# A change to a kernel

A Trainium2 kernel in raw Bass. Each change is traced through the code before it is run; then its result is given, and at the end why.

## The inputs

From the reference program:

~~~python
D_MODEL = 1024
BATCH = 1
SEQ = 512
DEPTH = 2
EPS = 1e-6
D_FF = -(-8 * D_MODEL // (3 * 256)) * 256
POOL_WINDOWS = (2, 4, 8, 16)
POOL_WIDTH = D_MODEL // 2
POOL_GROUP = POOL_WIDTH // len(POOL_WINDOWS)
HGRN_HEADS = 4
HGRN_DK = 128
HGRN_DV = (D_MODEL // 2) // HGRN_HEADS
HGRN_CHUNK = 64
HGRN_KW = HGRN_HEADS * HGRN_DK
HGRN_VW = HGRN_HEADS * HGRN_DV
HYB_IN = POOL_WIDTH + 2 * HGRN_KW + 2 * HGRN_VW
HYB_OUT = POOL_WIDTH + HGRN_VW
DIL_GROUPS = ((128, 1), (512, 4), (2048, 16))
ATT_HEADS_PER_GROUP = 8
ATT_HEAD_DIM = 64
ATT_GROUP_WIDTH = ATT_HEADS_PER_GROUP * ATT_HEAD_DIM
N_ATT_HEADS = len(DIL_GROUPS) * ATT_HEADS_PER_GROUP
ATT_QKV = 3 * len(DIL_GROUPS) * ATT_GROUP_WIDTH
ATT_OUT = ATT_GROUP_WIDTH
REL_BUCKETS = 32
REL_MAX_DIST = 2048
N_HYB = (DEPTH + 1) // 2
N_ATT = DEPTH // 2
PLE_DIM = 256
Q_BLOCK = 128
RNN_WIDTH = 512
RNN_BLOCKS = 8
CONV_WIDTH = 4
LRU_C = 8.0
DSA_HEADS = 8
DSA_HEAD_DIM = 64
IDX_HEADS = 4
IDX_DIM = 64
DSA_TOPK_MAX = 256
def setup_inputs(seed=0):
    out = dict(first_inputs(seed))
    for name, value in second_inputs(seed + 1).items():
        if name != "x":
            out[name + "_2"] = value
    return out
def setup_inputs(seed=0):
    import zlib
    import numpy as np
    out = dict(_drawn_inputs(seed))
    spreads = {}
    factors = {'hy_conv_b_2': 7.761,
     'hy_ga_b_2': 8.0,
     'hy_gx_b_2': 8.0,
     'mla_q_norm_2': 8.0,
     'mla_kv_norm_2': 8.0}
    for name, (base, spread) in spreads.items():
        noise = np.random.default_rng([zlib.crc32(name.encode()), seed]).standard_normal(out[name].shape)
        drawn = base * np.exp(spread * noise) if base else spread * noise
        out[name] = __import__('jax').numpy.asarray(drawn.astype(out[name].dtype))
    for name, factor in factors.items():
        out[name] = (out[name] * factor).astype(out[name].dtype)
    return out
~~~

## The kernel

This version passes the check below. Parts that the changes do not touch are left out, as marked.

~~~python
from contextlib import ExitStack
import numpy as np
import concourse.bass as bass
from concourse import mybir
F32 = mybir.dt.float32
F32R = mybir.dt.float32r
ACT = mybir.ActivationFunctionType
ALU = mybir.AluOpType
AX_X = mybir.AxisListType.X
P = 128
T = 512
TT = T // P
D = 1024
DC = D // P
# ... lines 15 to 19 left out
LEVELS = (64, 32, 16, 8, 4, 2, 1)
# ... lines 21 to 52 left out
def _vec_columns():
    at = 0
    for name, n in (("c", DC), ("ada_b", 96), ("norm_pre", 4 * DC), ("norm_post", 4 * DC), ("pool_scale", 4),
                    ("out_norm", 1), ("conv_w", 16), ("conv_b", 4), ("ga_b", 4), ("gx_b", 4), ("lam", 4),
                    ("ln1_g", 16), ("ln1_b", 16), ("ln2_g", 16), ("ln2_b", 16), ("q_norm", 4), ("kv_norm", 2), ("poolw", 4 * P),
# ... lines 58 to 64 left out
    at = 0
# ... lines 66 to 108 left out
class Counts:
    def __init__(self):
        self.v = {}
    def up(self, sem, by=1):
        e, o = self.v.get(id(sem), (0, 0))
        self.v[id(sem)] = (e, o + by)
        return e + (o + by)
    def at(self, sem):
        e, o = self.v.get(id(sem), (0, 0))
        return e + o
    def loop(self, eng, rounds, per):
        return Loop(self, eng, rounds, per)
class Loop:
    def __init__(self, counts, eng, rounds, per):
        self.c, self.eng, self.rounds, self.per = counts, eng, rounds, per
    def __enter__(self):
        self.start = {q: self.c.at(q) for q in self.per}
        self.cm = self.eng.Fori(0, self.rounds)
        i = self.cm.__enter__()
        for q, by in self.per.items():
            self.c.v[id(q)] = (i * by + self.start[q], 0)
        self.others = {k: v for k, v in self.c.v.items() if k not in [id(q) for q in self.per]}
        return i
    def __exit__(self, *e):
# ... lines 133 to 135 left out
        for q, by in self.per.items():
            assert self.c.v[id(q)][1] == by, (q, self.c.v[id(q)][1], by)
            self.c.v[id(q)] = (0, self.start[q] + by * self.rounds)
        assert {k: v for k, v in self.c.v.items() if k not in [id(q) for q in self.per]} == self.others
        return r
def program(nc, a, out, stop):
    with ExitStack() as ctx:
# ... lines 143 to 154 left out
        hhi = sb("hhi", [P, DC, T], F32R)
        hlo = sb("hlo", [P, DC, T], F32R)
# ... lines 157 to 163 left out
        mods = sb("mods", [P, 4, 24])
        small = sb("small", [P, 48])
        sq = sb("sq", [P, 2, T])
        tmp = sb("tmp", [P, 2, T])
        rstd = sb("rstd", [P, T])
        acc_first, acc = (q.rearrange("p (a n) -> p a n", a=2) for q in (tmp[:, 0, :], rstd[:, :]))
# ... lines 170 to 178 left out
        def vec(name, i=0, n=1):
            at, _ = VEC[name]
            return vecs[:, at + i:at + i + n]
# ... lines 182 to 187 left out
        def hin(c):
            return hhi[:, c, :], hlo[:, c, :]
        zq = sb("zq", [P, 4, T], F32, sc0)
        zg = sb("zg", [P, 4, T], F32, sc0 + 8192)
        zb = sb("zb", [P, 4, T], F32, sc1)
        zk = sb("zk", [P, 4, T], F32, sc1 + 8192)
# ... lines 194 to 196 left out
        zqe = sb("zqe", [P, 2, T], F32, h_at + 4096)
        zke = sb("zke", [P, 2, T], F32, h_at + 8192)
# ... lines 199 to 244 left out
        s.ready = ctx.enter_context(nc.semaphore("ready"))
# ... lines 246 to 254 left out
        s.h_ok = ctx.enter_context(nc.semaphore("h_ok"))
        s.y_ok = ctx.enter_context(nc.semaphore("y_ok"))
        s.sa_ok = ctx.enter_context(nc.semaphore("sa_ok"))
        s.x_ok = ctx.enter_context(nc.semaphore("x_ok"))
        s.dv = ctx.enter_context(nc.semaphore("dv"))
# ... lines 260 to 266 left out
        s.dve_to_pe = ctx.enter_context(nc.semaphore("dve_to_pe"))
# ... lines 268 to 276 left out
        s.pr_ok = ctx.enter_context(nc.semaphore("pr_ok"))
        s.tr_mm = ctx.enter_context(nc.semaphore("tr_mm"))
        s.pt_a = ctx.enter_context(nc.semaphore("pt_a"))
        s.pt_d = ctx.enter_context(nc.semaphore("pt_d"))
        s.pv_mm = ctx.enter_context(nc.semaphore("pv_mm"))
        s.o_ok = ctx.enter_context(nc.semaphore("o_ok"))
        s.ot_mm = ctx.enter_context(nc.semaphore("ot_mm"))
        s.yt_ok = ctx.enter_context(nc.semaphore("yt_ok"))
        s.sa_free = ctx.enter_context(nc.semaphore("sa_free"))
        s.p_in = ctx.enter_context(nc.semaphore("p_in"))
        s.p_ok = ctx.enter_context(nc.semaphore("p_ok"))
# ... lines 288 to 293 stand in the diff
        LB = [ctx.enter_context(nc.psum_tensor(f"lin{i}", [P, T], F32)) for i in range(4)]
        B4, B5, B6, B7 = (ctx.enter_context(nc.psum_tensor(f"bank{i}", [P, T], F32)) for i in range(4, 8))
        scratch = nc.dram_tensor("bias_rows", (3, 8, P, BIAS_PITCH), F32, kind="Internal")
        def heads_pair(hp):
            steps = []
            for j in range(TT):
                for hh in range(2):
                    rows, w = slice(64 * hh, 64 * hh + 64), P * (j + 1)
                    lo = P * max(0, j - 1)
                    seg = [(0, lo, w), (1, 0, w), (2, 0, w)]
                    at, qks, adds, vs = 0, [], [], []
# ... lines 305 to 313 left out
        def sparse_steps():
            steps = []
            for j in range(TT):
                w, moff = P * (j + 1), P * (0, 0, 2, 5)[j]
                for h in range(DSA_H):
                    rows, i = slice(64 * (h % 2), 64 * (h % 2) + 64), len(steps)
# ... lines 320 to 326 left out
        def mla_steps(g):
            steps = []
            for j in range(TT):
                for h in range(4):
                    w, tj, i = P * (j + 1), slice(j * P, (j + 1) * P), len(steps)
# ... lines 332 to 345 left out
        def _(sp):
# ... lines 347 to 373 left out
            sp.wait_ge(s.x_ok, 8 * stop)
# ... lines 375 to 377 left out
        def _(pool):
# ... lines 379 to 383 left out
            nc.gpsimd.memset(small[:, 11:12], 0.0).then_inc(s.ready, 1)
            def low(slot, size):
                pool.wait_ge(s.whi_ok, n.up(s.whi_ok))
                nc.gpsimd.tensor_tensor(wlo[:, slot, 0:size], raw[:, slot, 0:size],
                                        whi[:, slot, 0:size].bitcast(F32), ALU.subtract).then_inc(s.wlo_ok, 1)
# ... lines 389 to 397 left out
        def _(pe):
# ... lines 399 to 426 left out
            def tok_unit(slot, tile0, kc, wid, col0, cols, xs):
                for t in range(TT):
                    bank_free()
                    dst = LB[(tile0 + t) % 4]
                    for c in range(kc):
                        at = c * wid + col0
                        hi, lo = xs(c)
                        tk = slice(t * P, (t + 1) * P)
# ... lines 435 to 437 left out
            def lin(units, xs, chunks=None, after=None):
                _, kc, w = plan[st.u]
                first = None if chunks is None else (chunks, n.at(chunks))
                for j in range(units):
# ... lines 442 to 447 left out
            def lin_loop(units, xs, chunks=None, after=None):
                _, kc, w = plan[st.u]
                step = 4 * P // w
                assert units % step == 0 and step % 2 == 0
# ... lines 452 to 455 left out
                with n.loop(pe, units // step, moved) as i:
# ... lines 457 to 459 left out
                st.u += units
                st.tile += units * (w // P)
# ... lines 462 to 480 left out
            def hgrn_mixer():
                switch(s.ev_a)
                lin(6, hin, s.h_ok, lambda t: ada_sum(t, 2 * t))
                for _ in range(2):
                    pe.wait_ge(s.wlo_ok, n.up(s.wlo_ok))
                    tok_unit(st.u % 2, st.tile, DC, 256, 0, 256, hin)
                    st.u, st.tile = st.u + 1, st.tile + 4
                lin(2, hin)
                for g in range(4):
                    pe.wait_ge(s.dve_to_pe, n.up(s.dve_to_pe))
                    pe.matmul((B4, B5)[g % 2][:, :], vec("poolw", g * P, P), zw[:, g % 2, :], start=True, stop=True)\
                        .then_inc(s.pe_to_dve, 1)
                for h in range(HGRN_H):
                    for l in range(len(LEVELS) + 1):
                        pe.wait_ge(s.dve_to_pe, n.up(s.dve_to_pe))
                        q_, k_ = (zqe[:, l % 2, :], zke[:, l % 2, :]) if l < len(LEVELS) else (zq[:, h, :], zk[:, h, :])
                        for t in range(TT):
                            tk = slice(t * P, (t + 1) * P)
                            mm = pe.matmul((B4, B5)[l % 2][:, tk], k_[:, tk], q_[:, tk], start=True, stop=True)
                        mm.then_inc(s.pe_to_dve, 1)
                    pe.wait_ge(s.dve_to_pe, n.up(s.dve_to_pe))
                    for t in range(TT):
                        tk = slice(t * P, (t + 1) * P)
                        mm = pe.transpose(B7[:, tk], zke[:, 0, tk], ident)
                    mm.then_inc(s.pe_to_act, 1)
                    pe.wait_ge(s.act_to_pe, n.up(s.act_to_pe))
                    hv = slice(h * P, (h + 1) * P)
# ... lines 508 to 510 left out
                    for t in range(TT):
                        tk = slice(t * P, (t + 1) * P)
                        if t == 1:
                            pe.wait_ge(s.dve_to_pe, n.up(s.dve_to_pe))
                        mm = pe.matmul(B6[:, tk], zv[:, t, hv], za[:, t, :], start=True, stop=(t == 0))
                        if t:
                            mm = pe.matmul(B6[:, tk], zs[:, t - 1, :], zqe[:, 1, tk], start=False, stop=True)
# ... lines 518 to 577 left out
            def dilated_mixer():
                switch(s.ev_a)
                for hp in range(4):
                    lin(3, hin, s.h_ok if hp == 0 else None)
                    for cols in (256, 128):
                        pe.wait_ge(s.wlo_ok, n.up(s.wlo_ok))
                        tok_unit(st.u % 2, st.tile, DC, cols, 0, cols, hin)
# ... lines 585 to 593 left out
            def sparse_mixer():
                switch(s.ev_a)
                lin(2, hin, s.h_ok)
                pe.wait_ge(s.wlo_ok, n.up(s.wlo_ok))
                tok_unit(st.u % 2, st.tile, DC, 128, 0, 128, hin)
                st.u, st.tile = st.u + 1, st.tile + 4
                project_in()
                for j in range(1, TT):
                    for h in range(IDX_H):
                        k = (j - 1) * IDX_H + h
                        rows = slice(64 * (h % 2), 64 * (h % 2) + 64)
# ... lines 605 to 609 left out
                lin(6, hin)
                project_in()
                for t in range(4):
                    pe.wait_ge(s.dve_to_pe, n.up(s.dve_to_pe))
                    for k in range(2):
                        mm = pe.matmul((B4, B5)[k][:, :], vec("gates", (4 * k + t) * P, P), rg[:, 0, :],
# ... lines 616 to 621 left out
            def mla_mixer():
                switch(s.ev_a)
                lin(3, hin, s.h_ok)
                lin(1, hin)
# ... lines 626 to 630 left out
                hb = n.at(s.h_ok)
                for g in range(4):
                    fm_unit(st.u % 2, st.tile, 4, 3, hin, (s.h_ok, hb))
                    st.u, st.tile = st.u + 1, st.tile + 3
                    if g == 0:
                        pe.wait_ge(s.h_ok, hb + 6)
                        n.up(s.h_ok, 6)
                    fm_unit(st.u % 2, st.tile, 2, 2, lambda c: hin(4 + c), None, None, 512)
                    tok_unit(st.u % 2, st.tile + 2, 2, 512, 256, 256, lambda c: hin(4 + c))
                    st.u, st.tile = st.u + 1, st.tile + 6
                    project_in()
                    if g == 0:
                        pe.wait_ge(s.dve_to_pe, n.up(s.dve_to_pe))
                    pe.matmul(B6[:, :], con("perm"), qrr, start=True, stop=True).then_inc(s.pe_to_dve, 1)
                    pe.wait_ge(s.dve_to_pe, n.up(s.dve_to_pe))
# ... lines 646 to 648 left out
            def mlp():
                switch(s.ev_a)
                lin_loop(4, hin, s.h_ok)
                switch(s.ev_d)
                lin(2, lambda c: hidden(14 + c), s.p_ok)
                for part in range(2):
                    switch(s.ev_a)
                    lin_loop(8, hin)
# ... lines 657 to 661 left out
            def ffn(sums=None):
                switch(s.ev_d)
                lin_loop(FF_PARTS[0], hin, s.h_ok, sums and sums(0))
# ... lines 665 to 670 left out
                lin_loop(FF_PARTS[1], hin, None, sums and sums(28))
                lin(8, hidden, s.y_ok, sums_after)
            pe.wait_ge(s.ready, 1)
# ... lines 674 to 698 left out
        def _(act):
# ... lines 700 to 710 left out
            def read(units, per, func, dst, width=T, after=None):
                t0 = tile[0]
                for j in range(units):
                    for t in range(per):
                        k = j * per + t
                        act.wait_ge(s.mm, n.up(s.mm))
                        if t == per - 1:
# ... lines 718 to 720 left out
                        if after is not None:
                            after(k)
                tile[0] += units * per
            def squares(src, ready=None):
                for c in range(DC):
                    if ready is not None:
                        act.wait_ge(ready, n.up(ready))
                    if c >= 2:
                        act.wait_ge(s.ss_mm, n.up(s.ss_mm))
                    act.activation(sq[:, c % 2, :], src(c), ACT.Square).then_inc(s.sq_ok, 1)
# ... lines 731 to 739 stand in the diff
                    act.wait_ge(s.mm, n.up(s.mm))
                    if k % per == per - 1:
                        split_next()
                    if k >= 2:
                        act.wait_ge(s.ss_mm, n.up(s.ss_mm))
                    b = LB[(t0 + k) % 4]
                    act.activation(sq[:, k % 2, :], b[:, :], ACT.Square).then_inc(s.sq_ok, 1)
                    act.activation(m[:, k, :], b[:, :], ACT.Copy).then_inc(s.ev_a, 1)
                    n.up(s.ev_a)
                act.wait_ge(s.ss_mm, n.up(s.ss_mm, 2))
# ... lines 750 to 772 left out
            def silu_pair(t0, j):
                act.wait_ge(s.mm, n.up(s.mm))
                act.wait_ge(s.ev_d, n.up(s.ev_d, 2))
                act.activation(tmp[:, j, :], LB[(t0 + 2 * j) % 4][:, :], ACT.Silu).then_inc(s.sa_ok, 1)
                act.wait_ge(s.mm, n.up(s.mm))
            def hgrn_mixer():
# ... lines 779 to 781 left out
                read(2, 2, ACT.Silu, lambda k: zq[:, k, :], after=load_ada)
                read(2, 2, ACT.Silu, lambda k: zg[:, k, :], after=lambda k: load_ada(4 + k))
                read(2, 2, ACT.Copy, lambda k: zk[:, k, :])
                for h in range(HGRN_H):
# ... lines 786 to 788 left out
                    act.activation(tmp[:, h % 2, :], zk[:, h, :], ACT.Abs).then_inc(s.av, 1)
                    act.wait_ge(s.av, n.up(s.av))
                    act.activation(tmp[:, h % 2, :], tmp[:, h % 2, :], ACT.Exp, scale=-1.0).then_inc(s.av, 1)
                    act.wait_ge(s.av, n.up(s.av))
                    act.activation(tmp[:, h % 2, :], tmp[:, h % 2, :], ACT.Ln, bias=one_t).then_inc(s.act_to_dve, 1)
                act.wait_ge(s.dve_to_act, n.up(s.dve_to_act, 2))
                for h in range(HGRN_H):
                    act.activation(zk[:, h, :], zk[:, h, :], ACT.Exp).then_inc(s.act_to_dve, 1)
# ... lines 797 to 799 left out
                for h in range(HGRN_H):
                    for l in range(len(LEVELS) + 2):
# ... lines 802 to 809 left out
                    act.activation(rstd[:, :], B4[:, :], ACT.Sqrt, bias=eps_rms, scale=1.0 / P).then_inc(s.act_to_dve, 1)
# ... lines 811 to 833 left out
            def attention(steps):
# ... lines 835 to 842 left out
                for i in range(len(steps) + 3):
# ... lines 844 to 855 left out
                    if i < len(steps):
                        q = steps[i]
                        act.wait_ge(s.mx_ok, n.up(s.mx_ok))
                        act.activation(q.S[:, i % 2, 0:q.w], q.S[:, i % 2, 0:q.w], ACT.Exp,
                                       bias=mmax[:, i % 2:i % 2 + 1], accum_out=rsum[:, i % 2:i % 2 + 1])\
                            .then_inc(s.pr_ok, 1)
            def load_bias():
                act.wait_ge(s.x_ok, n.at(s.x_ok) + 1)
# ... lines 864 to 872 left out
            def dilated_mixer():
                for hp in range(4):
# ... lines 875 to 885 left out
                        act.wait_ge(s.mm, n.up(s.mm))
                        if k % 4 == 3:
                            split_next()
                        b = LB[(t0 + k) % 4]
                        if k < 4:
                            act.activation(vt[:, 0:2, k, :], b[:, 0:256].rearrange("p (g e) -> p g e", g=2), ACT.Copy)\
                                .then_inc(s.ev_a, 1)
                        else:
                            act.activation(vt[:, 2, k - 4, :], b[:, 0:P], ACT.Copy).then_inc(s.ev_a, 1)
                        n.up(s.ev_a)
                    tile[0] += 8
# ... lines 897 to 903 stand in the diff
                        split_next()
                    act.wait_ge(s.ev_d, n.up(s.ev_d) + 4)
                    if k >= 2:
                        act.wait_ge(s.ss_mm, n.up(s.ss_mm))
                    act.activation(sq[:, k % 2, :], m[:, k, :], ACT.Square).then_inc(s.sq_ok, 1)
                act.wait_ge(s.ss_mm, n.up(s.ss_mm, 2))
                tile[0] += DC
                act.activation(sq[:, 0, :], B5[:, :], ACT.Copy, scale=1.0 / D).then_inc(s.av, 1)
                act.activation(sq[:, 1, :], B5[:, :], ACT.Square, scale=1.0 / D).then_inc(s.act_to_dve, 1)
# ... lines 913 to 918 stand in the diff
                act.activation(small[:, 12:16], vec("lam", 0, 4), ACT.Abs).then_inc(s.av, 1)
                act.wait_ge(s.av, n.up(s.av))
                act.activation(small[:, 12:16], small[:, 12:16], ACT.Exp, scale=-1.0).then_inc(s.act_to_dve, 1)
                for k in range((TT - 1) * IDX_H):
                    act.wait_ge(s.pe_to_act, n.up(s.pe_to_act))
                    if k >= 2:
                        act.wait_ge(s.dve_to_act, n.up(s.dve_to_act))
                    w = P * (k // IDX_H + 2)
                    act.activation(tmp[:, k % 2, 0:w], (B4, B5)[k % 2][:, 0:w], ACT.Relu, scale=1.0 / 16)\
                        .then_inc(s.rl_ok, 1)
                act.wait_ge(s.dve_to_act, n.up(s.dve_to_act, 2))
# ... lines 930 to 932 left out
                for t in range(4):
                    act.wait_ge(s.pe_to_act, n.up(s.pe_to_act))
                    act.activation(rg[:, 1, :], B4[:, :], ACT.Sigmoid, bias=vec("ga_b", t)).then_inc(s.av, 1)
                    act.activation(rg[:, 2, :], B5[:, :], ACT.Sigmoid, bias=vec("gx_b", t)).then_inc(s.act_to_dve, 1)
                    n.up(s.av)
                    act.activation(rg[:, 6, :], yr[:, t, :], ACT.Square).then_inc(s.act_to_dve, 1)
                    act.wait_ge(s.dve_to_act, n.up(s.dve_to_act))
                    act.activation(rg[:, 3, :], rg[:, 1, :], ACT.Exp).then_inc(s.av, 1)
                    act.activation(rg[:, 4, :], rg[:, 1, :], ACT.Tanh, scale=-1.0).then_inc(s.av, 1)
                    act.wait_ge(s.av, n.up(s.av, 2))
                    act.activation(rg[:, 5, :], rg[:, 3, :], ACT.Square).then_inc(s.act_to_dve, 1)
                    act.wait_ge(s.dve_to_act, n.up(s.dve_to_act))
                    act.activation(rg[:, 6, :], rg[:, 6, :], ACT.Tanh, scale=0.7978845608028654).then_inc(s.act_to_dve, 1)
# ... lines 946 to 952 stand in the diff
                read(1, 1, ACT.Copy, lambda k: krr)
                act.wait_ge(s.ev_a, n.at(s.ev_a) + 4)
                for c in range(6):
                    if c >= 2:
                        act.wait_ge(s.ss_mm, n.up(s.ss_mm))
                    act.activation(sq[:, c % 2, :], m[:, c, :], ACT.Square).then_inc(s.sq_ok, 1)
                act.wait_ge(s.ss_mm, n.up(s.ss_mm, 2))
                act.activation(rstd[:, :], B4[:, :], ACT.Sqrt, bias=eps_rms, scale=1.0 / 512).then_inc(s.rms_ok, 1)
                act.activation(sq[:, 0, :], B5[:, :], ACT.Sqrt, bias=eps_rms, scale=1.0 / 256).then_inc(s.rms_ok, 1)
                for g in range(4):
                    t0 = tile[0]
                    for k in range(9):
# ... lines 965 to 967 left out
                        b = LB[(t0 + k) % 4]
                        if k in (0, 1, 3, 4):
                            at = 2 * k if k < 2 else 2 * k - 2
                            act.activation(qk[0:64, at, :], b[0:64, :], ACT.Copy).then_inc(s.av, 1)
                            n.up(s.av)
                            act.activation(qk[0:64, at + 1, :], b[64:P, :], ACT.Copy).then_inc(s.ev_a, 1)
                        elif k == 2:
                            act.activation(qrr, b[:, :], ACT.Copy).then_inc(s.ev_a, 1)
                        else:
                            act.activation(vm[:, k - 5, :], b[:, 0:256], ACT.Copy).then_inc(s.ev_a, 1)
# ... lines 978 to 984 stand in the diff
                for _ in range(2):
                    act.wait_ge(s.mm, n.up(s.mm, 4))
                    split_next()
                tile[0] += 8
                n.up(s.ev_d, 8)
                for part in range(2):
                    t0 = tile[0]
                    rounds = 3
                    def relu_unit(t0, j, last):
                        for t in range(2):
# ... lines 995 to 1000 left out
                            act.activation(tmp[:, t, :], LB[(t0 + 2 * j + t) % 4][:, :], ACT.Relu).then_inc(s.ev_a, 1)
                            n.up(s.ev_a)
                    with n.loop(act, rounds, {s.mm: 4, s.sa_free: 4, s.ev_a: 4, s_raw[0]: 16, s_raw[1]: 16}):
                        for j in range(2):
                            relu_unit(t0, j, False)
                    st.u += 2 * rounds
                    for j in range(2):
                        relu_unit(t0, j, True)
                    tile[0] += 16
                    if part == 0:
                        for _ in range(8):
                            act.wait_ge(s.mm, n.up(s.mm))
# ... lines 1013 to 1037 stand in the diff
            if stop > 5:
                mlp(0)
            if stop > 6:
                mla_mixer()
            if stop > 7:
                mlp(1)
        @block.vector
        def _(v):
            n = Counts()
            tile = [0]
            def chain(ins):
                ins.then_inc(s.dv, 1)
                v.wait_ge(s.dv, n.up(s.dv))
            def split_chunk(src, dst, done):
                hi, lo = dst
                chain(v.tensor_copy(hi, src))
                v.tensor_tensor(lo, src, hi.bitcast(F32), ALU.subtract).then_inc(done, 1)
                n.up(done)
            def recip():
                v.wait_ge(s.rms_ok, n.up(s.rms_ok))
                chain(v.reciprocal(rstd[:, :], rstd[:, :]))
# ... lines 1059 to 1068 stand in the diff
                    b = tmp[:, c % 2, :]
                    chain(v.tensor_tensor(b, m[:, c, :], rstd[:, :], ALU.mult))
                    v.scalar_tensor_tensor(x[:, c, :], b, mods[:, ls, 16 + c:17 + c], x[:, c, :], ALU.mult, ALU.add)\
                        .then_inc(s.x_ok, 1)
                v.wait_ge(s.x_ok, n.up(s.x_ok, 8))
            def ada_products(slot, landed, k, acc=acc):
                v.wait_ge(landed, n.up(landed, 16))
                v.wait_ge(s.ada_mm, n.up(s.ada_mm))
                b = acc[:, k % 2, :]
                chain(v.tensor_scalar(b, slot[:, 0:256], silu_c[:, 0:1], None, ALU.mult))
                for c in range(1, DC):
                    ins = v.scalar_tensor_tensor(b, slot[:, c * 256:c * 256 + 256], silu_c[:, c:c + 1], b,
                                                 ALU.mult, ALU.add)
# ... lines 1082 to 1084 left out
            def modulation(l0, nl):
                v.wait_ge(s.ada_mm, n.at(s.ada_mm) + 2)
                md = mods[:, l0:l0 + nl, :]
                chain(v.tensor_tensor(md, B5[:, 0:24 * nl].rearrange("p (l f) -> p l f", l=nl),
                                      vec("ada_b", 24 * l0, 24 * nl).rearrange("p (l f) -> p l f", l=nl), ALU.add))
                chain(v.scalar_tensor_tensor(md[:, :, 8:16], md[:, :, 8:16], 1.0,
                                             vec("norm_pre", 8 * l0, 8 * nl).rearrange("p (l f) -> p l f", l=nl),
                                             ALU.add, ALU.mult))
                chain(v.tensor_tensor(md[:, :, 16:24], md[:, :, 16:24],
                                      vec("norm_post", 8 * l0, 8 * nl).rearrange("p (l f) -> p l f", l=nl), ALU.mult))
# ... lines 1095 to 1098 left out
            def halves(ap, m_):
                return ap.rearrange("p (b two j) -> p b two j", two=2, j=m_)
            def hgrn_mixer():
# ... lines 1102 to 1105 left out
                for h in range(HGRN_H):
                    v.wait_ge(s.act_to_dve, n.up(s.act_to_dve))
                    b = tmp[:, h % 2, :]
                    chain(v.scalar_tensor_tensor(b, zk[:, h, :], 0.0, b, ALU.min, ALU.subtract))
                    chain(v.tensor_tensor_scan(zb[:, h, :], con("reset"), b, 0.0, ALU.mult, ALU.add))
                    v.tensor_tensor(zk[:, h, :], b, zk[:, h, :], ALU.subtract).then_inc(s.dve_to_act, 1)
                v.wait_ge(s.act_to_dve, n.up(s.act_to_dve, 4))
                v.wait_ge(s.ev_a, n.at(s.ev_a) + 4)
                for g, win in enumerate(POOL_WINDOWS):
                    src, k, w = zu[:, g, :], 1, 0
                    bufs = (tmp[:, 0, :], tmp[:, 1, :])
                    while k < win:
                        dst = bufs[w % 2]
                        v.tensor_copy(dst[:, 0:k], src[:, 0:k]).then_inc(s.dv, 1)
                        n.up(s.dv)
                        chain(v.tensor_tensor(dst[:, k:T], src[:, k:T], src[:, 0:T - k], ALU.add))
                        src, k, w = dst, 2 * k, w + 1
                    if g >= 2:
                        v.wait_ge(s.pe_to_dve, n.up(s.pe_to_dve))
                        chain(v.tensor_scalar(zt[:, :, :].rearrange("p t k -> p (t k)"), (B4, B5)[g % 2][:, :],
                                              vec("pool_scale", g - 2), None, ALU.mult))
                        split_chunk(zt[:, :, :].rearrange("p t k -> p (t k)"), hidden(g - 2), s.y_ok)
                    d = zw[:, g % 2, :]
                    v.tensor_tensor(d[:, 0:16], src[:, 0:16], con("inv", 16 * g, 16), ALU.mult).then_inc(s.dv, 1)
                    n.up(s.dv)
                    chain(v.tensor_scalar(d[:, 16:T], src[:, 16:T], 1.0 / win, None, ALU.mult))
                    v.tensor_tensor(d, d, zu[:, g, :], ALU.subtract).then_inc(s.dve_to_pe, 1)
                    n.up(s.dve_to_pe)
                for g in range(2, 4):
                    v.wait_ge(s.pe_to_dve, n.up(s.pe_to_dve))
                    v.wait_ge(s.y_ok, n.at(s.y_ok))
                    chain(v.tensor_scalar(zt[:, :, :].rearrange("p t k -> p (t k)"), (B4, B5)[g % 2][:, :],
                                          vec("pool_scale", g), None, ALU.mult))
                    split_chunk(zt[:, :, :].rearrange("p t k -> p (t k)"), hidden(g), s.y_ok)
                for h in range(HGRN_H):
                    v.wait_ge(s.y_ok, n.at(s.y_ok))
                    b = zb[:, h, :]
                    L = len(LEVELS)
                    def exponents(l):
                        e = ze[:, l % 2, :]
                        v.wait_ge(s.dve_to_pe, n.at(s.dve_to_pe))
                        if l < L:
                            k = LEVELS[l]
                            bb, ee = halves(b, k), halves(e, k)
                            r = bb[:, :, 0, k - 1:k].broadcast_to([P, T // (2 * k), k])
                            v.tensor_tensor(ee[:, :, 1, :], bb[:, :, 1, :], r, ALU.subtract).then_inc(s.dv, 1)
                            n.up(s.dv)
                            v.tensor_tensor(ee[:, :, 0, :], r, bb[:, :, 0, :], ALU.subtract).then_inc(s.dve_to_act, 1)
                        elif l == L:
                            v.tensor_copy(e, b).then_inc(s.dve_to_act, 1)
                        else:
                            bt, et = (y.rearrange("p (t j) -> p t j", t=TT) for y in (b, e))
                            end = bt[:, :, P - 1:P].broadcast_to([P, TT, P])
                            v.tensor_tensor(et, end, bt, ALU.subtract).then_inc(s.dve_to_act, 1)
                    def collect(l, done=s.dv):
                        v.wait_ge(s.pe_to_dve, n.up(s.pe_to_dve))
                        ps = (B4, B5)[l % 2][:, :].rearrange("p (t j) -> p t j", t=TT)
                        mask = (con("level", l * P, P) if l < L else ident).unsqueeze(1).broadcast_to([P, TT, P])
                        if l == 0:
                            chain(v.tensor_tensor(za[:, :, :], ps, mask, ALU.mult))
                        else:
                            chain(v.tensor_tensor(zt[:, :, :], ps, mask, ALU.mult))
                            v.tensor_tensor(za[:, :, :], za[:, :, :], zt[:, :, :], ALU.add).then_inc(done, 1)
                            v.wait_ge(done, n.up(done))
                    exponents(0)
                    for l in range(L):
# ... lines 1172 to 1180 stand in the diff
                    collect(L - 1)
                    exponents(L + 1)
                    v.wait_ge(s.act_to_dve, n.up(s.act_to_dve))
                    e = ze[:, L % 2, :]
                    collect(L)
                    chain(v.tensor_tensor(zqe[:, 1, :], zq[:, h, :], e, ALU.mult))
                    chain(v.tensor_copy(decay, e.rearrange("p (t j) -> p t j", t=TT)[:, :, P - 1:P]))
                    v.wait_ge(s.act_to_dve, n.up(s.act_to_dve))
                    v.tensor_tensor(zke[:, 0, :], zk[:, h, :], ze[:, (L + 1) % 2, :], ALU.mult).then_inc(s.dve_to_pe, 1)
                    v.wait_ge(s.dve_to_pe, n.up(s.dve_to_pe))
                    v.wait_ge(s.pe_to_dve, n.up(s.pe_to_dve))
                    chain(v.tensor_copy(zs[:, 0, :], B7[:, 0:P]))
                    chain(v.scalar_tensor_tensor(zs[:, 1, :], zs[:, 0, :], decay[:, 1:2], B7[:, P:2 * P],
                                                 ALU.mult, ALU.add))
                    v.scalar_tensor_tensor(zs[:, 2, :], zs[:, 1, :], decay[:, 2:3], B7[:, 2 * P:3 * P],
                                           ALU.mult, ALU.add).then_inc(s.dve_to_pe, 1)
                    n.up(s.dve_to_pe)
                    v.wait_ge(s.act_to_dve, n.up(s.act_to_dve))
                    chain(v.reciprocal(rstd[:, :], rstd[:, :]))
                    chain(v.tensor_tensor(tmp[:, 0, :], B6[:, :], rstd[:, :], ALU.mult))
                    chain(v.scalar_tensor_tensor(tmp[:, 0, :], tmp[:, 0, :], vec("out_norm"), zg[:, h, :],
                                                 ALU.mult, ALU.mult))
                    split_chunk(tmp[:, 0, :], hidden(4 + h), s.y_ok)
                n.up(s.dve_to_act, HGRN_H * (1 + len(LEVELS) + 2))
                skip(8)
            def swiglu_in(size, ada=False):
                t0 = tile[0]
                moved = {s.mm: 4, s.sa_ok: 2, s.dv: 2, s.ev_d: 4}
                if ada:
                    moved.update({s.dv: 2 + 2 * (DC - 1), s.ada_mm: 2, ada_in[0]: 16, ada_in[1]: 16})
                with n.loop(v, size // 2, moved) as i:
                    for j in range(2):
# ... lines 1213 to 1216 left out
                        v.tensor_tensor(sq[:, j, :], tmp[:, j, :], LB[(t0 + 2 * j + 1) % 4][:, :], ALU.mult)\
# ... lines 1218 to 1221 left out
                        v.tensor_tensor(lo, sq[:, j, :], hi.bitcast(F32), ALU.subtract).then_inc(s.y_ok, 1)
                tile[0] += 2 * size
            def ffn(ls, ada=False):
                pre_norm(ls)
# ... lines 1226 to 1233 left out
                for k in range(DC):
                    v.wait_ge(s.mm, n.up(s.mm))
                    v.tensor_tensor(m[:, k, :], m[:, k, :], LB[(tile[0] + k) % 4][:, :], ALU.add)\
# ... lines 1237 to 1239 left out
                post_norm(ls)
# ... lines 1241 to 1246 left out
            def attention(steps):
                group = []
                for i in range(len(steps) + 3):
                    if i < len(steps):
                        q = steps[i]
                        if q.slope is not None:
                            v.scalar_tensor_tensor(bh[:, 0:q.w], q.slope[1], q.slope[0], q.slope[2],
                                                   ALU.mult, ALU.add).then_inc(s.dv, 1)
                            v.wait_ge(s.dv, n.up(s.dv))
                        v.wait_ge(s.sc_mm, n.up(s.sc_mm))
                        for k, (bank, at, w, add, _) in enumerate(q.adds):
                            done = s.sc_rd if k == len(q.adds) - 1 else s.dv
                            src = bank[:, at:at + w] if len(q.adds) < 3 else bank[:, 0:w]
                            if add is None:
                                v.tensor_scalar(q.S[:, i % 2, at:at + w], src, q.scale, None, ALU.mult)\
                                    .then_inc(done, 1)
                            else:
                                v.scalar_tensor_tensor(q.S[:, i % 2, at:at + w], src, q.scale, add,
                                                       ALU.mult, ALU.add).then_inc(done, 1)
# ... lines 1266 to 1270 left out
                    if 2 <= i < len(steps) + 2 and steps[i - 2].last:
# ... lines 1272 to 1274 left out
                        v.wait_ge(s.dv, n.at(s.dv))
# ... lines 1276 to 1280 left out
                    if 1 <= i <= len(steps):
# ... lines 1282 to 1284 left out
                        v.reciprocal(rinv8[:, q.col // 64:q.col // 64 + 1], rsum[:, (i - 1) % 2:(i - 1) % 2 + 1])\
                            .then_inc(s.dv, 1)
                        n.up(s.dv)
# ... lines 1288 to 1295 left out
                    if i >= 3 and steps[i - 3].last:
                        q = steps[i - 3]
                        v.wait_ge(s.yt_ok, n.up(s.yt_ok))
                        if q.j == TT - 1:
                            for k in range(q.nout):
                                split_chunk(q.Y[:, k, :], hidden(q.chunk + k), s.y_ok)
                v.wait_ge(s.y_ok, n.at(s.y_ok))
            def dilated_mixer(ls):
                pre_norm(ls)
# ... lines 1305 to 1309 left out
                post_norm(ls)
            def add_tiles(fresh):
                for k in range(DC):
                    v.wait_ge(s.mm, n.up(s.mm))
                    b = LB[(tile[0] + k) % 4]
                    if fresh:
                        v.scalar_tensor_tensor(m[:, k, :], x[:, k, :], ALPHA, b[:, :], ALU.mult, ALU.add)\
                            .then_inc(s.ev_d, 1)
                    else:
                        chain(v.tensor_tensor(m[:, k, :], m[:, k, :], b[:, :], ALU.add))
                        v.scalar_tensor_tensor(m[:, k, :], x[:, k, :], ALPHA, m[:, k, :], ALU.mult, ALU.add)\
                            .then_inc(s.ev_d, 1)
                    n.up(s.ev_d)
                tile[0] += DC
            def layer_norm(g, b, i, again):
                v.wait_ge(s.act_to_dve, n.up(s.act_to_dve))
                v.scalar_tensor_tensor(rstd[:, :], B4[:, :], 1.0 / D, sq[:, 1, :], ALU.mult, ALU.subtract)\
                    .then_inc(s.dve_to_act, 1)
# ... lines 1328 to 1340 stand in the diff
                chain(v.tensor_scalar(q, e, 2.0, None, ALU.add))
                chain(v.reciprocal(q, q))
                chain(v.tensor_tensor(e, e, q, ALU.mult))
                chain(v.tensor_tensor(q, e, e, ALU.mult))
                chain(v.tensor_scalar(w, q, 1.0 / 15, 1.0 / 13, ALU.mult, ALU.add))
                for k in (11, 9, 7, 5, 3, 1):
                    chain(v.tensor_tensor(w, w, q, ALU.mult))
                    chain(v.tensor_scalar(w, w, 1.0 / k, None, ALU.add))
                chain(v.tensor_tensor(e, e, w, ALU.mult))
                chain(v.tensor_scalar(q, vec("lam", 0, 4), -1.0, 0.0, ALU.mult, ALU.max))
                chain(v.scalar_tensor_tensor(e, e, 2.0, q, ALU.mult, ALU.add))
                chain(v.tensor_scalar(e, e, -8.0, None, ALU.mult))
            def sparse_mixer():
                for c in range(DC):
                    split_chunk(x[:, c, :], hin(c), s.h_ok)
                skip(20)
                log_decay_scale()
                for j in range(1, TT):
                    w, off = P * (j + 1), P * (0, 0, 2, 5)[j]
                    isc = msk[:, off:off + w]
                    for h in range(IDX_H):
                        k = (j - 1) * IDX_H + h
                        v.wait_ge(s.rl_ok, n.up(s.rl_ok))
                        b, wt = tmp[:, k % 2, 0:w], vi[:, j, 64 + h:65 + h]
                        if h == 0:
                            v.tensor_scalar(isc, b, wt, None, ALU.mult).then_inc(s.dve_to_act, 1)
                        else:
                            v.scalar_tensor_tensor(isc, b, wt, isc, ALU.mult, ALU.add).then_inc(s.dve_to_act, 1)
                        n.up(s.dve_to_act)
                        v.wait_ge(s.dve_to_act, n.at(s.dve_to_act))
                for j in range(1, TT):
                    w, off = P * (j + 1), P * (0, 0, 2, 5)[j]
                    isc, diag = msk[:, off:off + w], msk[:, off + w - P:off + w]
                    chain(v.tensor_tensor(diag, diag, con("causal"), ALU.add))
# ... lines 1375 to 1379 left out
                for t in range(4):
                    xc, r_, ig, a_, th, w_, gt, hs = (rg[:, k, :] for k in range(8))
                    cw = lambda k: vec("conv_w", 4 * k + t)
                    chain(v.tensor_scalar(xc, xr[:, t, :], cw(3), vec("conv_b", t), ALU.mult, ALU.add))
                    for k in range(3):
                        d = 3 - k
                        ins = v.scalar_tensor_tensor(xc[:, d:T], xr[:, t, 0:T - d], cw(k), xc[:, d:T],
                                                     ALU.mult, ALU.add)
                        if k < 2:
                            chain(ins)
                    ins.then_inc(s.dve_to_pe, 1)
                    v.wait_ge(s.dve_to_pe, n.up(s.dve_to_pe))
# ... lines 1392 to 1396 left out
                    chain(v.tensor_scalar(gt, gt, 0.044715, 1.0, ALU.mult, ALU.add))
# ... lines 1398 to 1400 left out
                    v.scalar_tensor_tensor(w_, w_, 1.0, th, ALU.add, ALU.mult).then_inc(s.dve_to_act, 1)
                    n.up(s.dve_to_act)
                    v.wait_ge(s.act_to_dve, n.up(s.act_to_dve))
                    chain(v.scalar_tensor_tensor(gt, gt, 1.0, yr[:, t, :], ALU.add, ALU.mult))
                    v.wait_ge(s.act_to_dve, n.up(s.act_to_dve))
                    chain(v.tensor_tensor(w_, w_, ig, ALU.mult))
                    chain(v.tensor_tensor_scan(hs, a_, w_, 0.0, ALU.mult, ALU.add))
                    chain(v.scalar_tensor_tensor(hs, gt, 0.5, hs, ALU.mult, ALU.mult))
                    split_chunk(hs, hidden(t), s.y_ok)
# ... lines 1410 to 1414 left out
                layer_norm("ln1_g", "ln1_b", 0, stop > 5)
            def rotate(first, src):
                v.wait_ge(s.pe_to_dve, n.up(s.pe_to_dve))
                chain(v.tensor_tensor(tmp[:, 0, :], B6[:, :], con("sin"), ALU.mult))
                chain(v.tensor_tensor(tmp[:, 1, :], src, con("cos"), ALU.mult))
                for h in range(4):
                    r = slice(32 * h, 32 * h + 32)
                    ins = v.tensor_tensor(qk[64:96, first + h, :], tmp[r, 0, :], tmp[r, 1, :], ALU.add)
                    if h < 3:
                        chain(ins)
                ins.then_inc(s.dve_to_pe, 1)
                v.wait_ge(s.dve_to_pe, n.up(s.dve_to_pe))
            def mla_mixer():
                skip(7)
                for c in range(6):
                    if c in (0, 4):
                        root = rstd[:, :] if c == 0 else sq[:, 0, :]
                        v.wait_ge(s.rms_ok, n.up(s.rms_ok))
                        chain(v.reciprocal(root, root))
                    gain = vec("q_norm", c) if c < 4 else vec("kv_norm", c - 4)
                    chain(v.scalar_tensor_tensor(tmp[:, c % 2, :], m[:, c, :], gain, root, ALU.mult, ALU.mult))
                    split_chunk(tmp[:, c % 2, :], hin(c), s.h_ok)
                v.wait_ge(s.h_ok, n.at(s.h_ok))
# ... lines 1438 to 1443 left out
                layer_norm("ln1_g", "ln1_b", 1, stop > 7)
            def mlp(i):
                v.wait_ge(s.p_in, n.up(s.p_in, 16))
                for c in range(2):
                    split_chunk(pin[:, c, :], hidden(14 + c), s.p_ok)
# ... lines 1449 to 1456 left out
                for part in range(2):
                    t0 = tile[0]
                    with n.loop(v, 4, {s.mm: 4, s.ev_a: 4, s.dv: 4, s.sa_free: 4}) as r:
                        for t in range(4):
                            n.up(s.mm)
                            v.wait_ge(s.ev_a, n.up(s.ev_a) + 4)
                            v.tensor_tensor(sq[:, t % 2, :], tmp[:, t % 2, :], tmp[:, t % 2, :], ALU.mult)\
# ... lines 1464 to 1467 left out
                            v.tensor_tensor(lo, sq[:, t % 2, :], hi.bitcast(F32), ALU.subtract).then_inc(s.y_ok, 1)
                    n.up(s.y_ok, 16)
                    tile[0] += 16
                    if part == 0:
                        for k in range(8):
                            v.wait_ge(s.mm, n.up(s.mm))
                            v.tensor_tensor(m[:, k, :], m[:, k, :], LB[(tile[0] + k) % 4][:, :], ALU.add)\
# ... lines 1475 to 1478 left out
                layer_norm("ln2_g", "ln2_b", i, i == 0 and stop > 6)
# ... lines 1480 to 1489 left out
            pre_norm(0)
# ... lines 1491 to 1538 left out
        at = lambda kind, g: span(kind * 1536 + g * 512 + hp * P, P)
# ... lines 1540 to 1581 left out
def constants():
    p, f = np.arange(P)[:, None], np.arange(P)[None, :]
    level = []
    for k in LEVELS:
# ... lines 1586 to 1613 left out
def kernel(**inputs):
# ... lines 1615 to 1617 left out
    arrays = {
        "x": np.ascontiguousarray(v["x"][0].T.reshape(DC, P, T).transpose(1, 0, 2)),
        "w": weight_stream(v),
        "ada": np.concatenate([block_of(v["ada_w"][l, k], [P * c for c in range(DC)], slice(j, j + 256))
# ... lines 1622 to 1636 left out
~~~

## The check

Each version is built for the chip and then run in the instruction-level simulator with its race detector on. The run must end, and the outputs must be finite and agree with the reference within bounds. A version can fail by a data race, a semaphore race, a deadlock, NaN or inf, wrong values, a read of memory that it has not written, or a refusal by the build. The simulator fills memory that was never written with NaN and refuses most reads of bytes that still belong to an earlier tile.

## Change 1, to the kernel above

~~~diff
--- before.py
+++ after.py
@@ -288,6 +288,8 @@
         s.rl_ok = ctx.enter_context(nc.semaphore("rl_ok"))
         s.top_ok = ctx.enter_context(nc.semaphore("top_ok"))
         s.ada_acc = ctx.enter_context(nc.semaphore("ada_acc"))
+        s.nb_ok = ctx.enter_context(nc.semaphore("nb_ok"))
+        s.hi_ok = ctx.enter_context(nc.semaphore("hi_ok"))
         ada_b_in = [ctx.enter_context(nc.semaphore(f"ada_b_in{i}")) for i in range(4)]
         ada_in = [ctx.enter_context(nc.semaphore(f"ada_in{i}")) for i in range(6)]
         s_raw = (s.raw0, s.raw1)
@@ -731,9 +733,13 @@
                 act.wait_ge(s.ss_mm, n.up(s.ss_mm, 2))
             def root(scale, eps):
                 act.activation(rstd[:, :], B4[:, :], ACT.Sqrt, bias=eps, scale=scale).then_inc(s.rms_ok, 1)
-            def pre_norm(ready=s.x_ok):
+            def pre_norm(ls, ready=s.x_ok):
                 squares(lambda c: x[:, c, :], ready)
                 root(1.0 / D, eps_rms)
+                for c in range(DC):
+                    act.wait_ge(s.nb_ok, n.up(s.nb_ok))
+                    act.activation(hhi[:, c, :], tmp[:, c % 2, :], ACT.Identity, bias=mods[:, ls, c:c + 1])\
+                        .then_inc(s.hi_ok, 1)
             def out_tiles(units, per, src=None):
                 t0 = tile[0]
                 for k in range(DC):
@@ -897,7 +903,7 @@
                     attention(heads_pair(hp))
                 out_tiles(2, 4)
                 root(1.0 / D, eps_rms)
-            def z_squares(units, per):
+            def z_squares(per, bias, again):
                 for k in range(DC):
                     act.wait_ge(s.mm, n.up(s.mm))
                     if k % per == per - 1:
@@ -913,6 +919,11 @@
                 n.up(s.av)
                 act.wait_ge(s.dve_to_act, n.up(s.dve_to_act))
                 act.activation(rstd[:, :], rstd[:, :], ACT.Sqrt, bias=eps_ln).then_inc(s.rms_ok, 1)
+                for c in range(DC):
+                    act.wait_ge(s.nb_ok, n.up(s.nb_ok))
+                    if again:
+                        act.activation(hhi[:, c, :], tmp[:, c % 2, :], ACT.Identity, bias=bias(c)).then_inc(s.hi_ok, 1)
+                    act.activation(x[:, c, :], tmp[:, c % 2, :], ACT.Identity, bias=bias(c)).then_inc(s.x_ok, 1)
             def sparse_mixer():
                 read(2, 2, ACT.Copy, lambda k: qk[:, k, :])
                 read(1, 4, ACT.Copy, lambda k: vi[:, k, :], P)
@@ -946,7 +957,7 @@
                     act.wait_ge(s.dve_to_act, n.up(s.dve_to_act))
                     act.activation(rg[:, 5, :], rg[:, 5, :], ACT.Sqrt).then_inc(s.act_to_dve, 1)
                 attention(sparse_steps())
-                z_squares(4, 2)
+                z_squares(2, lambda c: vec("ln1_b", c), stop > 5)
             def mla_mixer():
                 t0 = tile[0]
                 read(3, 2, ACT.Copy, lambda k: m[:, k, :])
@@ -978,7 +989,7 @@
                         n.up(s.ev_a)
                     tile[0] += 9
                     attention(mla_steps(g))
-                z_squares(4, 2)
+                z_squares(2, lambda c: vec("ln1_b", 8 + c), stop > 7)
             def mlp(i):
                 act.dma_start(pin[:, :, :], a["p"][i]).then_inc(s.p_in, 16)
                 read(4, 2, ACT.Sigmoid, lambda k: m[:, k, :])
@@ -1013,25 +1024,25 @@
                             split_next()
                         tile[0] += 8
                         n.up(s.ev_d, 8)
-                z_squares(8, 1)
+                z_squares(1, lambda c: vec("ln2_b", 8 * i + c), i == 0 and stop > 6)
             act.wait_ge(s.vecs_in, 16)
             act.wait_ge(s.ready, 1)
             act.activation(silu_c, vec("c", 0, 8), ACT.Silu).then_inc(s.silu_ok, 1)
             for u in range(2):
                 split(u, plan[u][1] * plan[u][2])
             act.wait_ge(s.x_in, 16)
-            pre_norm(None)
+            pre_norm(0, None)
             hgrn_mixer()
             if stop > 1:
-                pre_norm()
+                pre_norm(1)
                 ffn(True)
             if stop > 2:
                 load_bias()
-                pre_norm()
+                pre_norm(2)
                 write_bias()
                 dilated_mixer()
             if stop > 3:
-                pre_norm()
+                pre_norm(3)
                 ffn()
             if stop > 4:
                 sparse_mixer()
@@ -1059,10 +1070,18 @@
             def pre_norm(ls):
                 recip()
                 for c in range(DC):
-                    b = tmp[:, c % 2, :]
-                    chain(v.tensor_tensor(b, x[:, c, :], rstd[:, :], ALU.mult))
-                    chain(v.tensor_scalar(b, b, mods[:, ls, 8 + c:9 + c], mods[:, ls, c:c + 1], ALU.mult, ALU.add))
-                    split_chunk(b, hin(c), s.h_ok)
+                    if c >= 2:
+                        v.wait_ge(s.h_ok, n.at(s.h_ok))
+                    v.scalar_tensor_tensor(tmp[:, c % 2, :], x[:, c, :], mods[:, ls, 8 + c:9 + c], rstd[:, :],
+                                           ALU.mult, ALU.mult).then_inc(s.nb_ok, 1)
+                    if c:
+                        low_part(c - 1, mods[:, ls, c - 1:c])
+                low_part(DC - 1, mods[:, ls, DC - 1:DC])
+            def low_part(c, shift):
+                v.wait_ge(s.hi_ok, n.up(s.hi_ok))
+                v.scalar_tensor_tensor(hlo[:, c, :], tmp[:, c % 2, :], shift, hhi[:, c, :].bitcast(F32),
+                                       ALU.add, ALU.subtract).then_inc(s.h_ok, 1)
+                n.up(s.h_ok)
             def post_norm(ls):
                 recip()
                 for c in range(DC):
@@ -1172,9 +1191,13 @@
                         exponents(l + 1)
                         v.wait_ge(s.act_to_dve, n.up(s.act_to_dve))
                         e = ze[:, l % 2, :]
-                        v.tensor_tensor(zqe[:, l % 2, :], zq[:, h, :], e, ALU.mult).then_inc(s.dv, 1)
+                        eh, qh, kh, qd, kd = (halves(y, LEVELS[l]) for y in (
+                            e, zq[:, h, :], zk[:, h, :], zqe[:, l % 2, :], zke[:, l % 2, :]))
+                        qn, kn = (slice(1, 2), slice(0, 1)) if h or l >= 2 else (slice(0, 2), slice(0, 2))
+                        v.tensor_tensor(qd[:, :, qn, :], qh[:, :, qn, :], eh[:, :, qn, :], ALU.mult).then_inc(s.dv, 1)
                         n.up(s.dv)
-                        v.tensor_tensor(zke[:, l % 2, :], zk[:, h, :], e, ALU.mult).then_inc(s.dve_to_pe, 1)
+                        v.tensor_tensor(kd[:, :, kn, :], kh[:, :, kn, :], eh[:, :, kn, :], ALU.mult)\
+                            .then_inc(s.dve_to_pe, 1)
                         n.up(s.dve_to_pe)
                         if l:
                             collect(l - 1, s.dve_to_pe if l == L - 1 else s.dv)
@@ -1328,13 +1351,16 @@
                 recip()
                 for c in range(DC):
                     y = tmp[:, c % 2, :]
+                    if c >= 2:
+                        v.wait_ge(s.x_ok, n.up(s.x_ok))
+                        v.wait_ge(s.h_ok, n.at(s.h_ok))
                     chain(v.tensor_tensor(y, m[:, c, :], sq[:, 0, :], ALU.subtract))
-                    chain(v.tensor_tensor(y, y, rstd[:, :], ALU.mult))
-                    v.tensor_scalar(x[:, c, :], y, vec(g, 8 * i + c), vec(b, 8 * i + c), ALU.mult, ALU.add)\
-                        .then_inc(s.x_ok, 1)
-                    v.wait_ge(s.x_ok, n.up(s.x_ok))
-                    if again:
-                        split_chunk(x[:, c, :], hin(c), s.h_ok)
+                    v.scalar_tensor_tensor(y, y, vec(g, 8 * i + c), rstd[:, :], ALU.mult, ALU.mult).then_inc(s.nb_ok, 1)
+                    if again and c:
+                        low_part(c - 1, vec(b, 8 * i + c - 1))
+                if again:
+                    low_part(DC - 1, vec(b, 8 * i + DC - 1))
+                v.wait_ge(s.x_ok, n.up(s.x_ok, 2))
             def log_decay_scale():
                 e, q, w = small[:, 12:16], small[:, 28:32], small[:, 36:40]
                 v.wait_ge(s.act_to_dve, n.up(s.act_to_dve))
~~~

### Trace

1. The hunks in order.
- H1: new semaphores `nb_ok`, `hi_ok`.
- H2: ACT `pre_norm(ls, ready)` gains 8 trips: wait `nb_ok`, Identity of `tmp[:, c%2]` plus `mods[:, ls, c]` into `hhi[:, c]` (F32R), increment `hi_ok`.
- H3, H4: `z_squares(per, bias, again)` gains 8 trips: wait `nb_ok`, optional `hhi` write (`hi_ok`), `x[:, c]` write (`x_ok`).
- H5 to H7: call sites, biases `ln1_b`, `ln2_b`, `ls` 0 to 3.
- H8: DVE `pre_norm` writes `tmp`, increments `nb_ok`; new `low_part` waits `hi_ok`, writes `hlo`, increments `h_ok`.
- H9: HGRN level products write only halves of `zqe`, `zke` when `h or l >= 2`.
- H10: DVE `layer_norm` writes `tmp` and, with `again`, `hlo` through `low_part`; `x_ok` increments move to ACT.

2. Counts. `nb_ok`: DVE adds 8 per norm, ACT waits 8 per norm, eight norms on each side. `hi_ok`: 8 per `pre_norm`, 8 per layer norm with `again`. The flags pair up: `stop > 5`, `i == 0 and stop > 6`, `stop > 7` on both engines. `h_ok` still gains 8 per `pre_norm` and 8 per layer norm with `again`. In `layer_norm`, `x_ok` waits are +1 for c = 2..7 and a final +2: total 8, against ACT's 8 increments. `sp.wait_ge(s.x_ok, 8 * stop)` is still met.

3. DVE `pre_norm` by hand, bases taken as 0. c=0 writes slot 0, `nb_ok`=1. c=1 writes slot 1, `nb_ok`=2; `low_part(0)` waits `hi_ok`>=1, reads slot 0, `h_ok`=1. c=2 waits `h_ok`>=1, then overwrites slot 0; both ACT's read of chunk 0 (through `hi_ok`) and the `low_part(0)` read are complete. c=5 waits `h_ok`>=4, the count after `low_part(3)`, which last read slot 1. The last `low_part(7)` waits `hi_ok`>=8. Does `low_part` read a finished `tmp`? The chain `nb_ok`, ACT, `hi_ok` covers it. ACT trip c needs only `nb_ok` c+1, issued ahead of the wait on `hi_ok` c, so no cycle forms.

4. Entry to `pre_norm`: is slot 0 free? `post_norm` ends in `v.wait_ge(s.x_ok, n.up(s.x_ok, 8))`, and `recip()` follows. ACT's read of `mods` is new. `modulation` ends in `chain`, on DVE, so `nb_ok` carries it provided it precedes DVE's `pre_norm`; DVE reads the same `mods` row in the instruction that raises `nb_ok`. The `modulation` calls are left out.

5. ACT overwrites `hhi`, which PE read in the previous sublayer. ACT reaches the write after `nb_ok`, behind `recip()`, `rms_ok`, the `ss_mm` wait and the later matmuls of that sublayer. The Trainium skill, "PSUM — Partial Sum Buffer", states that matmuls start and complete in program order, so the earlier `hin` reads are done.

6. `layer_norm` by hand. c=2 waits `x_ok`>=base+1: ACT's `x[:, 0]` write, which read slot 0. With `again`, the `hhi` read of slot 0 is covered by `hi_ok`, then `h_ok`. c=7 waits base+6, chunk 5, slot 1: right. ACT's counter never counts these `x_ok` increments, but its later uses (`squares(..., s.x_ok)`, `load_bias`) all come before the first layer norm. ACT's `x` write against DVE's reads in `add_tiles`: ACT has waited `ev_d` for all 8 chunks in `z_squares`. DVE's next reads of `x` follow the final +2 wait.

7. After `layer_norm`, does ACT collide in `tmp` with itself or DVE? `relu_unit` writes `tmp` after waits on `s.mm` (lines 995 to 1000 left out). The first matmul groups consume all 8 `h_ok` chunks, so `low_part(7)` and `hi_ok`=8 are complete. The ACT `x[:, 7]` read of slot 1 is covered by DVE's +2 wait, which precedes the `p_ok` splits that PE waits on before the relu tiles. In `mla_mixer` DVE writes `tmp` after the same wait. After the ACT `pre_norm`, `silu_pair` and the HGRN Abs writes follow `s.mm` waits likewise.

8. Operands. ACT writes F32R `hhi` with Identity and a `[P,1]` SBUF bias; Identity sits in every table set. Whether the build accepts a float32r output on ACT, the Trainium skill does not say; nothing printed refuses it. `low_part` has two SBUF tensors and one pointer scalar, all from partition 0. Values: hi = round(b + shift), lo = (b + shift) − hi; `(x·scale)·rstd` only reorders two products. Biases match: `vec("ln1_b", 8 + c)` against `vec(b, 8*i + c)` with i=1.

9. H9, written bytes. For h=0, l=0 and l=1 write both slots whole; later levels write q half 1 and k half 0. The strided operands are 4-D, `[P, b, 1, j]`, like those in `exponents`. PE reads whole tiles `k_[:, tk]`, `q_[:, tk]`, so the other halves come from earlier writes under the same names; nothing unwritten is read. `zqe` and `zke` lie at `h_at + 4096` and `+ 8192`; if that aliases `hhi`, the full writes at h=0 replace it, and no h write falls between heads.

10. H9, values. `B[key, query]` = Σ over partitions of k[d, key]·q[d, query]; a stale column spoils only its own row or column. `exponents` gives half 1 `b − r` (query decay) and half 0 `r − b` (key decay), so the level mask should keep key in half 0, query in half 1, both fresh. The mask construction (lines 1586 to 1613) is left out. Masked entries are multiplied by 0, safe only if finite. Stale contents are earlier q·e or k·e products. Within a block b falls, so `b − r` in half 1 and `r − b` in half 0 are at most 0; blocks of 128 or fewer sit inside a token tile. The leftovers `zqe[:, 1]` = q·exp(b) and `zke[:, 0]` = k·exp(end − b) are bounded too. No inf arises.

11. H9, ordering. The increments (`dv`, `dve_to_pe`) and their counts are unchanged. Slot reuse: level l writes slot l%2, read by PE at level l−2, and `collect(l − 2)` in the previous trip waited `pe_to_dve` for it. Stale halves read by PE were written earlier on DVE, and `exponents` waits `dve_to_pe` at its full count before the next level. At h+1, l=0, slot 0 was read by the transposes and slot 1 by the `B6` matmuls of head h; DVE has passed the `pe_to_dve` and `act_to_dve` waits behind them.

12. Removed waits. The `chain` calls around `tmp` are replaced by steps 3 and 6. The per-chunk `x_ok` wait guarded the split's read of `x`, which no longer exists. `rstd` and `sq[:, 0]` reads by DVE finish before `nb_ok`=8, which ACT awaits before any later write to them.

13. Weighing. No fault follows from the printed lines. The riskiest new access is DVE's overwrite of `tmp[:, c%2]` while ACT reads it, closed by `v.wait_ge(s.x_ok, n.up(s.x_ok))` and `v.wait_ge(s.h_ok, n.at(s.h_ok))` at c >= 2. What remains open is the F32R output on ACT and the unprinted level mask. The version is expected to pass.

Verdict before the run: it passes the check (chance of passing: 77 in 100).

### Result

The version passed the check.

## Why change 1 passed

A near version read memory that it had not written, or went out of bounds:

~~~text
RuntimeError: Attempt to read data for sbuf tensor zke_73 (id: 30) accessed memory that's potentially conflicting with
  - hhi_53 (line 149, 
~~~

From that version to this one:

~~~diff
--- before.py
+++ after.py
@@ -1194,7 +1194,8 @@
                         eh, qh, kh, qd, kd = (halves(y, LEVELS[l]) for y in (
                             e, zq[:, h, :], zk[:, h, :], zqe[:, l % 2, :], zke[:, l % 2, :]))
-                        v.tensor_tensor(qd[:, :, 1, :], qh[:, :, 1, :], eh[:, :, 1, :], ALU.mult).then_inc(s.dv, 1)
+                        qn, kn = (slice(1, 2), slice(0, 1)) if h or l >= 2 else (slice(0, 2), slice(0, 2))
+                        v.tensor_tensor(qd[:, :, qn, :], qh[:, :, qn, :], eh[:, :, qn, :], ALU.mult).then_inc(s.dv, 1)
                         n.up(s.dv)
-                        v.tensor_tensor(kd[:, :, 0, :], kh[:, :, 0, :], eh[:, :, 0, :], ALU.mult)\
+                        v.tensor_tensor(kd[:, :, kn, :], kh[:, :, kn, :], eh[:, :, kn, :], ALU.mult)\
                             .then_inc(s.dve_to_pe, 1)
                         n.up(s.dve_to_pe)
~~~

The weakest place was the half-width level products in the HGRN mixer. PE reads whole token tiles, `k_[:, tk]` and `q_[:, tk]`, of `zke[:, l % 2, :]` and `zqe[:, l % 2, :]`, while the new products write only half 1 of `zqe` and half 0 of `zke`. Both tensors sit at `h_at` offsets, and the message shows that `zke` shares bytes with `hhi`.

The line that keeps it right is `qn, kn = (slice(1, 2), slice(0, 1)) if h or l >= 2 else (slice(0, 2), slice(0, 2))`. At h=0, l=0 fills slot 0 whole and l=1 fills slot 1 whole. Later levels and heads find the other half already written under the same name, with finite products that the level mask multiplies away.

The near version wrote `kd[:, :, 0, :]` from the first level. At h=0, l=0 (level 64), columns 64 to 127 of each 128-column tile of `zke` slot 0 still belonged to `hhi`. The likely refused read is the first level matmul, whose `k_` operand spans them; `zqe` had the mirror gap. The rule is the checker's: most reads of bytes still owned by an earlier tensor are refused, as the one in the message was. In the original kernel the full-width products covered this. On a chip (not run), harm would depend on whether the stale bytes were finite, since the mask multiplies them by zero.

The trace in hindsight. No step that bears on the verdict proved false. One detail of step 9 is wrong: the operands in `exponents`, such as `ee[:, :, 1, :]`, use an integer index and match the three-dimensional `[P, T // (2 * k), k]` of `r`, so they are not 4-D like the new slices `qn` and `kn`. Step 9 decided it: it found that h=0, l=0 and l=1 write both slots whole before any half write, and the near version's message confirms the overlap with `hhi` that step 9 put only as a condition. Steps 4 (`modulation` calls), 7 (the `relu_unit` waits and the DVE loops of `mlp`), 9 (`h_at`) and 10 (mask construction) rested on left-out lines. The pass settles for the check that the build accepts a float32r output on ACT and that the level mask keeps key half 0 against query half 1. It settles nothing about the chip.

To carry over. When a change narrows a write to part of a buffer that a matmul still reads whole, check that each slot is first written in full under its own name, above all where the buffer is placed on another tensor's bytes. Check also that the stale part is finite if a mask only multiplies it by zero.
